# A change to a kernel

A Trainium2 kernel in Tile. Each change is traced through the code before it is run; then its result is given, and at the end why.

## The inputs

From the reference program:

~~~python
D_MODEL = 1024
BATCH = 1
SEQ = 256
DEPTH = 2
ATTN_HEADS = 8
ATTN_HEAD_DIM = 128
ATTN_WIDTH = ATTN_HEADS * ATTN_HEAD_DIM
MOBA_BLOCK = 256
MOBA_TOPK = 3
MOBA_QUERY_BLOCK = 32
SSM_HEADS = 16
SSM_HEAD_DIM = 64
SSM_WIDTH = SSM_HEADS * SSM_HEAD_DIM
SSM_GROUPS = 2
SSM_STATE = 128
SSM_CONV = 4
SSM_CHUNK = 128
SSM_CONV_CH = SSM_WIDTH + 2 * SSM_GROUPS * SSM_STATE
SGU_GROUPS = 8
SGU_GROUP_DIM = 128
SGU_WIDTH = SGU_GROUPS * SGU_GROUP_DIM
SGU_CHUNK = 128
N_BRANCHES = 3
FFN_HIDDEN = 2816
NORM_EPS = 1e-6
IN_SIZES = (ATTN_WIDTH, ATTN_WIDTH, ATTN_WIDTH, SSM_WIDTH, SSM_CONV_CH, SSM_HEADS,
            SGU_WIDTH, SGU_WIDTH, N_BRANCHES * D_MODEL)
IN_COLS = sum(IN_SIZES)
kernel_name = "hybrid_moba_ssd_gmlp_macaron_block"
F32 = jnp.float32
_drawn_inputs = setup_inputs
def setup_inputs(seed: int = 0) -> dict:
    key = jax.random.key(seed)
    ks = jax.random.split(key, 32)
    L = DEPTH
    def nrm(k, shape, scale):
        return jax.random.normal(k, shape, F32) * scale
    def gain(k, shape):
        return 1.0 + 0.05 * jax.random.normal(k, shape, F32)
    dt0 = jnp.exp(jax.random.uniform(ks[9], (L, SSM_HEADS), F32)
                  * (jnp.log(0.1) - jnp.log(0.001)) + jnp.log(0.001))
    return {
        "x": jax.random.normal(ks[0], (BATCH, SEQ, D_MODEL), F32),
        "ffn1_pre_g": gain(ks[1], (L, D_MODEL)),
        "ffn1_w_gu": nrm(ks[2], (L, D_MODEL, 2 * FFN_HIDDEN), D_MODEL ** -0.5),
        "ffn1_w_down": nrm(ks[3], (L, FFN_HIDDEN, D_MODEL), FFN_HIDDEN ** -0.5),
        "ffn1_post_g": gain(ks[4], (L, D_MODEL)),
        "mix_pre_g": gain(ks[5], (L, D_MODEL)),
        "w_in": nrm(ks[6], (L, D_MODEL, IN_COLS), D_MODEL ** -0.5),
        "conv_w": nrm(ks[7], (L, SSM_CONV, SSM_CONV_CH), SSM_CONV ** -0.5),
        "conv_b": nrm(ks[8], (L, SSM_CONV_CH), 0.02),
        "dt_bias": dt0 + jnp.log(-jnp.expm1(-dt0)),
        "a_log": jnp.log(jax.random.uniform(ks[10], (L, SSM_HEADS), F32, 1.0, 16.0)),
        "d_skip": gain(ks[11], (L, SSM_HEADS)),
        "ssm_norm_g": gain(ks[12], (L, SSM_WIDTH)),
        "sgu_ln_g": gain(ks[13], (L, SGU_WIDTH)),
        "sgu_ln_b": nrm(ks[14], (L, SGU_WIDTH), 0.02),
        "sgu_w": nrm(ks[15], (L, SGU_GROUPS, SGU_CHUNK, SGU_CHUNK), SGU_CHUNK ** -0.5),
        "sgu_b": gain(ks[16], (L, SGU_GROUPS, SGU_CHUNK)),
        "p_attn": nrm(ks[17], (L, ATTN_WIDTH, D_MODEL), ATTN_WIDTH ** -0.5),
        "p_ssm": nrm(ks[18], (L, SSM_WIDTH, D_MODEL), SSM_WIDTH ** -0.5),
        "p_sgu": nrm(ks[19], (L, SGU_WIDTH, D_MODEL), SGU_WIDTH ** -0.5),
        "w_out": nrm(ks[20], (L, D_MODEL, D_MODEL), D_MODEL ** -0.5),
        "mix_post_g": gain(ks[21], (L, D_MODEL)),
        "ffn2_pre_g": gain(ks[22], (L, D_MODEL)),
        "ffn2_w_gu": nrm(ks[23], (L, D_MODEL, 2 * FFN_HIDDEN), D_MODEL ** -0.5),
        "ffn2_w_down": nrm(ks[24], (L, FFN_HIDDEN, D_MODEL), FFN_HIDDEN ** -0.5),
        "ffn2_post_g": gain(ks[25], (L, D_MODEL)),
    }
def setup_inputs(seed=0):
    import zlib
    import numpy as np
    out = dict(_drawn_inputs(seed))
    spreads = {}
    factors = {'conv_b': 2.718, 'sgu_ln_g': 3.265, 'sgu_ln_b': 8.0}
    for name, (base, spread) in spreads.items():
        noise = np.random.default_rng([zlib.crc32(name.encode()), seed]).standard_normal(out[name].shape)
        drawn = base * np.exp(spread * noise) if base else spread * noise
        out[name] = __import__('jax').numpy.asarray(drawn.astype(out[name].dtype))
    for name, factor in factors.items():
        out[name] = (out[name] * factor).astype(out[name].dtype)
    return out
~~~

## The kernel

This version passes the check below. Parts that the changes do not touch are left out, as marked.

~~~python
from contextlib import ExitStack
import numpy as np
import concourse.bass as bass
import concourse.tile as tile
from concourse import mybir
from concourse._compat import with_exitstack
F32 = mybir.dt.float32
BF16 = mybir.dt.bfloat16
F32R = mybir.dt.float32r
AF = mybir.ActivationFunctionType
ALU = mybir.AluOpType
AX = mybir.AxisListType
P = 128
L = 2
S = 256
NT = S // P
D = 1024
KD = D // P
FF = 2816
KF = FF // P
NH = 8
HD = 128
SH = 16
SP = 64
SG = 2
CT = 12
EPS = 1e-6
NEG = -1e30
C_GELU = 0.7978845608028654
A_GELU = 0.044715
FCH = [512] * 5 + [256]
C_ID, C_TRI, C_MASK, C_DIST, C_FOLD, C_SEL, C_N = 0, 128, 256, 384, 640, 656, 664
G_F1, G_MX, G_F2, G_SSM, G_CW, G_CB, G_N = 0, 8, 16, 24, 32, 80, 92
RAW, SPLIT, HOLD, START, NEAR, PACE = 6, 11, 6, 2, 1, 0
B4, B2 = 12, 6
ACC, TR = 5, 3
W = {'gw': 6.5, 'tr': 0, 'parts': 0, 'sq': 1.3, 'lead': 3.9, 'sq2': 5.2, 'hh': 5.2, 'x0': 0.65, 'cv': 5.2, 'cs': 6.5, 'xs': 0, 'dt1': 2.6, 'dt2': 0, 'dt3': 5.2, 'cb': 2.6, 'w1': 1.3, 'w2': 5.2, 'ys': 3.9, 'qk': 3.9, 'vv': 0, 'qs': 0, 'ex': 0, 'p1': 10.4, 'p2': 0, 'p3': 3.9, 'ge': 0, 'ln': 10.4, 'sv': 0, 'yc': 9.1, 'mg': 3.9}
@with_exitstack
def trunk(ctx, tc, a):
    nc = tc.nc
    V, A, G, T = nc.vector, nc.scalar, nc.gpsimd, nc.tensor
    cst = ctx.enter_context(tc.tile_pool(name="cst", bufs=1))
    ring = ctx.enter_context(tc.tile_pool(name="ring", bufs=1))
    big = ctx.enter_context(tc.tile_pool(name="big", bufs=1))
    sm = ctx.enter_context(tc.tile_pool(name="sm", bufs=2))
    psum = ctx.enter_context(tc.tile_pool(name="psum", bufs=1, space=bass.MemoryType.PSUM))
    ctx.enter_context(tc.manual_schedule())
    def b4(name, shape=(P, 1024), dt=F32):
        return big.tile(list(shape), dt, name=name, tag="b4", bufs=B4)
    def b2(name, shape=(P, 512), dt=F32):
        return big.tile(list(shape), dt, name=name, tag="b2", bufs=B2)
    def acc(name):
        return psum.tile([P, 512], F32, name=name, tag="acc", bufs=ACC)
    def accs(name):
        slots = {}
        def dst(key, t):
            if (key, t) not in slots:
                slots[key, t] = acc(name)
            return slots[key, t]
        return slots, dst
    def tr(name):
        return psum.tile([P, 512], F32, name=name, tag="tr", bufs=TR)
    def small(name, n, dt=F32, bufs=2):
        return sm.tile([P, n], dt, name=name, tag=name, bufs=bufs)
    con = cst.tile([P, C_N], F32, name="con")
    par = cst.tile([P, L, G_N], F32, name="par")
    h = [cst.tile([P, D], F32, name=f"h{t}") for t in range(NT)]
    ident, tri, mask = (con[:, o:o + P] for o in (C_ID, C_TRI, C_MASK))
    alibi = [con[:, C_DIST + P:C_FOLD], con[:, C_DIST:C_FOLD]]
    hpar = cst.tile([P, L, 3, SH], F32, name="hpar")
    ones = cst.tile([P, P], F32, name="ones")
    V.memset(ones, 1.0)
    nhalf = cst.tile([P, 1], F32, name="nhalf")
    G.memset(nhalf, -0.5)
    fold = con[:2 * SH, C_FOLD:C_FOLD + SH]
    sel = cst.tile([P, 8], F32R, name="sel")
    def row(name, l, width=D):
        t = b4(f"row_{name}{l}")
        src = a[name]
        nc.sync.dma_start(t[:, :width], bass.AP(tensor=src.tensor, offset=src.offset + l * width,
                                                  ap=[[0, P], [1, width]]))
        return t
    tasks = []
    def spawn(g, wait=0):
        e = [g, wait, False]
        tasks.append(e)
        return e
    def step(e):
        try:
            e[1] = next(e[0]) or 0
        except StopIteration:
            e[2] = True
            tasks.remove(e)
    def tick(us):
        for e in list(tasks):
            if e[2]:
                continue
            e[1] -= us
            if e[1] <= 0:
                step(e)
    def finish(*es):
        for e in es:
            while not e[2]:
                step(e)
# ... lines 105 to 116 left out
    NB = len(blocks)
    raws, parts = {}, {}
    todo = []
    def load(i):
        if i < NB:
            raws[i] = ring.tile([P, 1024], F32, name="raw", tag="raw", bufs=RAW)
            nc.sync.dma_start(raws[i], blocks[i])
    def open_first():
        hi, lo = (ring.tile([P, 1024], F32R, name=n, tag=n, bufs=SPLIT) for n in ("whi", "wlo"))
        w = raws.pop(0)
        for o in (0, 512):
            c = slice(o, o + 512)
            A.copy(hi[:, c], w[:, c])
            V.tensor_tensor(lo[:, c], w[:, c], hi[:, c].bitcast(F32), op=ALU.subtract)
            parts[0] = (hi, lo)
            yield 0
        load(RAW)
    def split(i):
        if i >= NB:
            return
        hi = ring.tile([P, 1024], F32R, name="whi", tag="whi", bufs=SPLIT)
        lo = ring.tile([P, 1024], F32R, name="wlo", tag="wlo", bufs=SPLIT)
        w = raws.pop(i)
        A.copy(hi, w)
        V.tensor_tensor(lo, w, hi.bitcast(F32), op=ALU.subtract)
        parts[i] = (hi, lo)
        load(i + RAW)
    def done(i):
        del parts[i]
        todo.append(i + SPLIT)
    def need(i):
        while i not in parts:
            split(todo.pop(0))
    lead = [0]
    chains = [0]
    clock, paced = [0.0], [-9.0]
    def pump(us):
        clock[0] += us
        tick(us)
        if todo and clock[0] - paced[0] >= PACE and (chains[0] == 0 or todo[0] - lead[0] <= NEAR):
            paced[0] = clock[0]
            split(todo.pop(0))
    pos = [0]
    def unit(i, t, items, xh, xl, dst):
        hi, lo = parts[i]
        for k, off, n, key, first, last in items:
            o = dst(key, t)[:, :n]
            T.matmul(o, xh(k, t), hi[:, off:off + n], start=first, stop=False)
            T.matmul(o, xh(k, t), lo[:, off:off + n], start=False, stop=False)
            T.matmul(o, xl(k, t), hi[:, off:off + n], start=False, stop=last)
    def gemm(items, xh, xl, dst, head=0, tail=0, on_done=None, ends=False):
        n = len(items)
        i0 = pos[0]
        pos[0] += n
        order = [(j, t, items[j]) for j in range(head, n - tail) for t in range(NT)]
        def by_tile(lo, hi, ends=False):
            keys = sorted({it[3] for j in range(lo, hi) for it in items[j]})
            out = []
            for t in range(NT):
                if t == 0 or ends:
                    out += [(j, t, [it for it in items[j] if it[3] == key]) for key in keys for j in range(lo, hi)]
                else:
                    out += [(j, t, items[j]) for j in range(lo, hi)]
            return [p for p in out if p[2]]
        order = by_tile(0, head) + order + by_tile(n - tail, n, ends)
        final = {j: n_ for n_, (j, _, _) in enumerate(order)}
        for n_, (j, t, part) in enumerate(order):
            need(i0 + j)
            lead[0] = max(lead[0], i0 + j)
            unit(i0 + j, t, part, xh, xl, dst)
            if final[j] == n_:
                done(i0 + j)
            if on_done is not None:
                for it in part:
                    if it[5]:
                        on_done(it[3], t)
            pump(len(part) * 0.65 * part[0][2] / 512)
    def gemm_w(n, x, name, out):
        i0 = pos[0]
        pos[0] += n
        for j in range(n):
# ... lines 198 to 202 left out
            for k in range(KD):
# ... lines 204 to 212 left out
                if k % 4 == 3:
                    pump(1.39)
    def chunk(key, kt=KD, n=512):
        per = 1024 // n
        return [[(b * per + j, j * n, n, key, b * per + j == 0, b * per + j == kt - 1) for j in range(per)]
                for b in range(kt // per)]
    def rsqrt(ss, name, scale, eps=EPS, coef=1.0):
        ss = list(ss)
        v = small(name + "v", 1)
        G.tensor_scalar(v, ss[0], scale / coef ** 2, eps / coef ** 2, op0=ALU.mult, op1=ALU.add)
        if len(ss) > 1:
            G.tensor_scalar(v, ss[1], scale / coef ** 2, v, op0=ALU.mult, op1=ALU.add)
        r = small(name, 1, bufs=4)
        G.tensor_tensor(r, v, nhalf, op=ALU.pow)
        return r
    def sumsq(src, name):
        ss = small(name, 1, bufs=4)
        junk = b2("junk", (P, src.shape[-1]), BF16)
        A.activation(junk, src, AF.Square, accum_out=ss)
        return ss
    def halves(ps, hi, lo):
        p3 = ps.rearrange("p (k t) -> p k t", k=4)
        A.copy(hi, p3)
        V.tensor_tensor(lo, p3, hi.bitcast(F32), op=ALU.subtract)
    def to_parts(src, hi, lo, gcol=None, scale=None, cut=((0, 4), (4, 8)), gap=W["parts"], made=None):
        for k0, k1 in cut:
            m = k1 - k0
# ... lines 240 to 262 left out
    class XT:
        def __init__(self, name):
            self.hi, self.lo = {}, {}
            self.name = name
        def new(self, t):
            self.hi[t] = b4(f"{self.name}h{t}", (P, KD, P), F32R)
            self.lo[t] = b4(f"{self.name}l{t}", (P, KD, P), F32R)
            return self.hi[t], self.lo[t]
        def h(self, k, t):
            return self.hi[t][:, k, :]
        def l(self, k, t):
            return self.lo[t][:, k, :]
    class XW:
        def __init__(self):
            self.all = None
        def new(self, t):
            if self.all is None:
                self.all = big.tile([P, KD, 2 * NT, P], F32R, name="xw", tag="xw", bufs=1)
            return self.all[:, :, t, :], self.all[:, :, NT + t, :]
        def h(self, k, t):
            return self.all[:, k, t, :]
        def l(self, k, t):
            return self.all[:, k, NT + t, :]
    def pre(t, x, r2, gcol, cut, made):
        yield from to_parts(h[t], *x.new(t), gcol=gcol, cut=cut, gap=2.0, made=made)
        yield W["sq"]
        r2[t] = rsqrt([sumsq(h[t], "s2")], "r2", 1.0 / D)
    class After:
        def __init__(self, slots, nxt, factor=1.0):
            self.factor = factor
            nxt = (nxt[0](), *nxt[1:])
            self.slots, self.nxt, self.ready, self.tasks = slots, nxt, set(), {}
        def __call__(self, key, t):
            self.ready.add((key, t))
            if t not in self.tasks:
                self.tasks[t] = spawn(self.run(t, *self.nxt))
        def run(self, t, grow, coef, x, r2, gcol, out):
            ss, pg = [], []
            for q in range(2):
                while (q, t) not in self.ready:
                    yield 0
                ss.append(sumsq(self.slots[q, t], "s1"))
                g = b2("pg")
                V.tensor_tensor(g, self.slots[q, t], grow[:, q * 512:q * 512 + 512], op=ALU.mult)
                pg.append(g)
                if q == 1:
                    chains[0] += 1
            r = rsqrt(ss, "r1", 1.0 / (D * self.factor ** 2), coef=coef / self.factor)
            ends = out is not None and t == NT - 1
            wide = 256 if ends else 512
            for n, o in enumerate(range(0, D, wide)):
                c, g = slice(o, o + wide), pg[o // 512][:, o % 512:o % 512 + wide]
                if ends and n == 0:
                    A.activation(g, g, AF.Copy, scale=r)
                    G.tensor_tensor(h[t][:, c], g, h[t][:, c], op=ALU.add)
                else:
                    V.scalar_tensor_tensor(h[t][:, c], g, r, h[t][:, c], op0=ALU.mult, op1=ALU.add)
                if out is not None and not ends:
                    nc.sync.dma_start(out[t * P:(t + 1) * P, c], h[t][:, c])
            if ends:
                for q, o in ((nc.sync, 256), (nc.scalar, 512), (nc.sync, 768), (nc.scalar, 0)):
                    q.dma_start(out[t * P:(t + 1) * P, o:o + 256], h[t][:, o:o + 256])
            if out is None:
                yield W["lead"]
                yield from to_parts(h[t], *x.new(t), gcol=gcol)
            chains[0] -= 1
            if out is None:
                yield W["sq2"]
                r2[t] = rsqrt([sumsq(h[t], "s2")], "r2", 1.0 / D)
    def ffn(x, r2, nxt, head=HOLD):
        hT = {}
        es = {}
        def evac(c, t, g, u, w):
            s = b2("silu")
            A.activation(s[:, :w], g[:, :w], AF.Silu, scale=r2[t])
            while u() is None:
                yield 0
            hh = b2("hh")
            V.scalar_tensor_tensor(hh[:, :w], u()[:, :w], r2[t], s[:, :w], op0=ALU.mult, op1=ALU.mult)
            yield W["hh"]
            n = w // P
            pt = tr("htr")
            for j in range(n):
                T.transpose(pt[:, j * P:(j + 1) * P], hh[:, j * P:(j + 1) * P], ident)
            if c not in hT:
                new = b4 if n > 2 else b2
                hT[c] = (new("hTh", (P, NT, n, P), F32R), new("hTl", (P, NT, n, P), F32R))
            hi, lo = (z[:, t] for z in hT[c])
            p3 = pt[:, :w].rearrange("p (k t) -> p k t", k=n)
            A.copy(hi, p3)
            V.tensor_tensor(lo, p3, hi.bitcast(F32), op=ALU.subtract)
        def gated(c, w):
            slots, dst = accs("gu")
            full = {}
            def on_done(key, t):
                if key == 0:
                    es[c, t] = spawn(evac(c, t, slots[0, t], lambda: full.get(t), w))
                else:
                    full[t] = slots[1, t]
            gemm(chunk(0, n=w) + chunk(1, n=w), x.h, x.l, dst, head=head if c == 0 else 0, on_done=on_done)
        for c, w in enumerate(FCH):
            gated(c, w)
        items = [[(k, 512 * j, 512, j, k == 0, k == KF - 1) for j in range(2)] for k in range(KF)]
        def hx(i):
            def get(k, t):
                finish(es[k // 4, t])
                return hT[k // 4][i][:, t, k % 4, :]
            return get
        slots, dst = accs("dn")
        after = After(slots, nxt)
        gemm(items, hx(0), hx(1), dst, tail=HOLD, on_done=after, ends=nxt[-1] is not None)
        return after.tasks
    def dt_weights(l):
        raw = small("dtraw", KD * SH, bufs=1)
        nc.sync.dma_start(raw, a["wdt"][l])
        yield 26.0
        w = small("dtw", KD * 2 * SH, F32R, 1).rearrange("p (k n) -> p k n", k=KD)
        r3 = raw.rearrange("p (k n) -> p k n", k=KD)
        V.tensor_copy(w[:, :, :SH], r3)
        V.tensor_tensor(w[:, :, SH:], r3, w[:, :, :SH].bitcast(F32), op=ALU.subtract)
        wdt[l] = w
    wdt = {}
    def spatial_weights(l):
        ws = b4("wsp", (P, 8, P))
        nc.sync.dma_start(ws, a["sgw"][l].rearrange("g j i -> j g i"))
        sb = b4("sgub", (P, 8, P))
        src = a["sgu_b"]
        nc.sync.dma_start(sb.rearrange("p g i -> p (g i)"),
                          bass.AP(tensor=src.tensor, offset=src.offset + l * D, ap=[[0, P], [1, D]]))
        gb = row("sgu_ln_g", l), row("sgu_ln_b", l), sb
        yield W["gw"]
        V.tensor_tensor(ws, ws, tri[:, None, :].to_broadcast([P, 8, P]), op=ALU.mult)
        wsp[l] = ws, *gb
    wsp = {}
    def mixer(l, x, r2, nxt):
        pl = par[:, l, :]
        def project(name, head=0, nch=1):
            slots, dst = accs(name)
            items = []
            for c in range(nch):
                items += chunk(c)
            gemm(items, x.h, x.l, dst, head=head)
            return [[slots[c, t] for t in range(NT)] for c in range(nch)]
        halfr = {}
        rb = {}
        def factors():
            for t in range(NT):
                halfr[t] = small("halfr", 1, bufs=4)
                G.tensor_scalar(halfr[t], r2[t], 0.5, 0.0, op0=ALU.mult, op1=ALU.add)
        def factor_rows():
            ps = tr("rb")
            for t in range(NT):
                dg = b2("diag", (P, P))
                V.tensor_scalar(dg, ident, r2[t], None, op0=ALU.mult)
                T.matmul(ps[:, t * P:(t + 1) * P], ones, dg, start=True, stop=True)
            rb[0] = small("rb", S, bufs=1)
            A.copy(rb[0], ps[:, :S])
            yield 0
        def joined(o, parts, f=1.0):
            for j in range(4):
                while j not in parts:
                    yield 0
                ps = parts.pop(j)
                A.copy(o[:, j, :], ps[:, S:])
                V.tensor_tensor(o[:, j, :], ps[:, :S], o[:, j, :], op=ALU.add)
            finish(rows[0])
            V.scalar_tensor_tensor(o, o, f, rb[0][:, None, :].to_broadcast([P, 4, S]), op0=ALU.mult, op1=ALU.mult)
        def columns(name, task, *args):
            parts = {}
            e = spawn(task(*args, parts))
            gemm_w(4, x.x, name, parts)
            return e
        xs = {}
        bc = {}
        st = {}
        def conv(c, parts):
            xc = b4("xc", (P, 4, S))
            yield from joined(xc, parts)
            o = b4("conv", (P, 4, S))
            w = lambda j, k: pl[:, G_CW + 4 * (4 * c + j) + k:G_CW + 4 * (4 * c + j) + k + 1]
            for j in range(4):
                ct = 4 * c + j
                A.activation(o[:, j, :], xc[:, j, :], AF.Identity, scale=w(j, 3),
                             bias=pl[:, G_CB + ct:G_CB + ct + 1])
            for jj in (0, 2):
                for k in range(3):
                    s = 3 - k
                    for j in (jj, jj + 1):
                        V.scalar_tensor_tensor(o[:, j, s:], xc[:, j, :S - s], w(j, k), o[:, j, s:],
                                               op0=ALU.mult, op1=ALU.add)
                yield W["cv"]
            A.activation(o, o, AF.Silu)
            yield W["cs"]
            if c < 2:
                for t in range(NT):
                    if t not in xs:
                        xs[t] = b4(f"xs{t}")
                    pt = tr("xstr")
                    for j in range(4):
                        T.transpose(pt[:, j * P:(j + 1) * P], o[:, j, t * P:(t + 1) * P], ident)
                    A.copy(xs[t][:, 512 * c:512 * c + 512], pt)
                    yield W["xs"]
            else:
                bc["T"] = o
                pt = tr("btr")
# ... lines 468 to 471 left out
        def dt_task(wdt):
# ... lines 473 to 511 left out
            ea = small("ea", SH, bufs=1)
            A.activation(ea, hpar[:, l, 1, :], AF.Exp)
            dta = small("dta", n, bufs=1)
            d3 = lambda q: q.rearrange("p (t h) -> p t h", t=NT)
            V.scalar_tensor_tensor(d3(dta), d3(dt), -1.0, ea[:, None, :].to_broadcast([P, NT, SH]),
                                   op0=ALU.mult, op1=ALU.mult)
            dtg = small("dtg", 4 * 40, bufs=1)
            G.memset(dtg, 0.0)
            d4 = dtg.rearrange("p (j r) -> p j r", j=4)
            for o in (0, 32):
                V.tensor_copy(d4[:, :, o:o + 8], dta.rearrange("p (g j) -> p j g", j=4))
            yield W["dt3"]
            pr = tr("acsT")
            for j in range(4):
                T.matmul(pr[:40, j * P:(j + 1) * P], d4[:, j, :], tri, start=True, stop=True)
            sums = b2("acsr", (P, 512), F32R)
            G.memset(sums.bitcast(F32), 0.0)
            A.copy(sums[:40, :], pr[:40, :])
            V.tensor_tensor(sums[32:40, :], pr[32:40, :], sums[32:40, :].bitcast(F32), op=ALU.subtract)
            pa = tr("acs")
            T.matmul(pa[:, 0:n], tri, dta, start=True, stop=True)
            T.matmul(pa[:, n:n + SH], ones, dta[:, 0:SH], start=True, stop=True)
            nacs = small("nacs", n, bufs=1)
            V.tensor_scalar(nacs, pa[:, 0:n], -1.0, None, op0=ALU.mult)
            eac = small("eac", SH, bufs=1)
            A.activation(eac, pa[:, SH:n], AF.Exp)
            dec = small("dec", SH, bufs=1)
            V.tensor_tensor(dec, pa[:, n:n + SH], nacs[:, 0:SH], op=ALU.add)
            A.activation(dec, dec, AF.Exp)
            V.tensor_tensor(dec, dec, dt[:, 0:SH], op=ALU.mult)
            st.update(dt=dt, sums=sums, nacs=nacs, eac=eac, dec=dec)
        zs = {}
        def z_evac(c, ps):
            for t in range(NT):
                if t not in zs:
                    zs[t] = b4(f"zs{t}")
                A.activation(zs[t][:, 512 * c:512 * c + 512], ps[t], AF.Silu,
                             scale=r2[t])
            yield 0
        h3 = lambda q, n=SH: q.rearrange("p (h e) -> p h e", h=n)
        def ssd(ysx, rs):
            bT = lambda g, t: bc["T"][:, g, t * P:(t + 1) * P]
            cT = lambda g, t: bc["T"][:, 2 + g, t * P:(t + 1) * P]
            pc = tr("cb")
            for t in range(NT):
                for g in range(SG):
                    T.matmul(pc[:, (2 * t + g) * P:(2 * t + g + 1) * P], bT(g, t), cT(g, t), start=True, stop=True)
            cb = b2("cbt")
            A.copy(cb, pc)
            xw = b4("xw")
            V.tensor_tensor(h3(xw), h3(xs[0]), st["dec"][:, :, None].to_broadcast([P, SH, SP]), op=ALU.mult)
            yield W["cb"]
            xdt, y = {}, {}
            def scaled(t):
                y[t] = b4(f"y{t}")
                V.tensor_tensor(h3(y[t]), h3(xs[t]), hpar[:, l, 2, :, None].to_broadcast([P, SH, SP]),
                                op=ALU.mult)
                xdt[t] = xs[t]
                V.tensor_tensor(h3(xdt[t]), h3(xs[t]),
                                st["dt"][:, t * SH:(t + 1) * SH, None].to_broadcast([P, SH, SP]), op=ALU.mult)
            ws = {}
            def weights(t, q):
                pb = tr("seg")
                g = t * 4 + q
                T.matmul(pb, sel[:, g:g + 1].to_broadcast([P, P]), st["sums"], start=True, stop=True)
                w = b2("ssw", (P, 4, P))
                V.tensor_tensor(w, pb.rearrange("p (h i) -> p h i", h=4),
                                mask[:, None, :].to_broadcast([P, 4, P]), op=ALU.add)
                for j in range(4):
                    c = t * SH + q * 4 + j
                    A.activation(w[:, j, :], w[:, j, :], AF.Exp, bias=st["nacs"][:, c:c + 1])
                cc = 2 * t + q // 2
                V.tensor_tensor(w, w, cb[:, None, cc * P:(cc + 1) * P].to_broadcast([P, 4, P]), op=ALU.mult)
                ws[t, q] = w
            state = b4("state")
            for t in range(NT):
                for g in range(SG):
                    weights(t, 2 * g)
                    if g == 0:
                        scaled(t)
                    yield W["w1"]
                    weights(t, 2 * g + 1)
                    if t == 0:
                        pst = tr("state")
                        T.matmul(pst, bc["b"][:, g * P:(g + 1) * P], xw[:, 512 * g:512 * g + 512],
                                 start=True, stop=True)
                        A.copy(state[:, 512 * g:512 * g + 512], pst)
                    yield W["w2"]
                    c = slice(512 * g, 512 * g + 512)
                    py = tr("yd")
                    for q in (2 * g, 2 * g + 1):
                        for j in range(4):
                            hh = q * 4 + j
                            T.matmul(py[:, (hh - 8 * g) * SP:(hh - 8 * g + 1) * SP], ws[t, q][:, j, :],
                                     xdt[t][:, hh * SP:(hh + 1) * SP], start=True, stop=True)
                        ws.pop((t, q))
                    V.tensor_tensor(y[t][:, c], py, y[t][:, c], op=ALU.add)
                    if t == 1:
                        po = tr("yo")
                        T.matmul(po, cT(g, 1), state[:, c], start=True, stop=True)
                        tmp = b2("yo")
                        V.tensor_tensor(h3(tmp, 8), h3(po, 8),
                                        st["eac"][:, 8 * g:8 * g + 8, None].to_broadcast([P, 8, SP]), op=ALU.mult)
                        V.tensor_tensor(y[t][:, c], y[t][:, c], tmp, op=ALU.add)
                    V.tensor_tensor(y[t][:, c], y[t][:, c], zs[t][:, c], op=ALU.mult)
                rs[t] = rsqrt([sumsq(y[t], "sy")], "rs", 1.0 / D)
                yield W["ys"]
                yield from to_parts(y[t], *ysx.new(t), gcol=pl[:, G_SSM:G_SSM + 8])
        qk = {}
        def qk_evac(which, c, parts):
            qk[which, c] = b4(f"{which}T", (P, 4, S))
            yield from joined(qk[which, c], parts, float(HD) ** -0.5 if which == "q" else 1.0)
        vv = {}
        def v_evac(c, ps):
            for t in range(NT):
                if t not in vv:
                    vv[t] = b4(f"v{t}")
                A.activation(vv[t][:, 512 * c:512 * c + 512], ps[t], AF.Copy, scale=r2[t])
            yield W["vv"]
        def attention(yax, free):
            for t in range(NT):
                while t and not free:
                    yield 0
                n = (t + 1) * P
                per = 512 // n
                sc = {}
                mx = small("mx", NH)
                for g in range(2):
                    sc[g] = (b4 if t else b2)("sc", (P, 4, n))
                    for u in range(0, 4, per):
                        ps = tr("qk")
                        for j in range(per):
                            hh = u + j
                            T.matmul(ps[:, j * n:(j + 1) * n], qk["q", g][:, hh, t * P:(t + 1) * P],
                                     qk["k", g][:, hh, 0:n], start=True, stop=True)
                        for j in range(per):
                            hh = u + j
                            V.scalar_tensor_tensor(sc[g][:, hh, :], alibi[t], 2.0 ** -(4 * g + hh + 1),
                                                   ps[:, j * n:(j + 1) * n], op0=ALU.mult, op1=ALU.add)
                        yield W["qs"]
                    V.reduce_max(mx[:, 4 * g:4 * g + 4], sc[g], axis=AX.X)
                nmx = small("nmx", NH)
                V.tensor_scalar(nmx, mx, -1.0, None, op0=ALU.mult)
                den = small("den", NH)
                for g in range(2):
                    for j in range(4):
                        c = slice(4 * g + j, 4 * g + j + 1)
                        A.activation(sc[g][:, j, :], sc[g][:, j, :], AF.Exp, bias=nmx[:, c], accum_out=den[:, c])
                    yield W["ex"]
                rden = small("rden", NH)
                V.reciprocal(rden, den)
                for g in range(2):
                    V.tensor_tensor(sc[g], sc[g], rden[:, 4 * g:4 * g + 4, None].to_broadcast([P, 4, n]), op=ALU.mult)
                hi, lo = yax.new(t)
                for g in range(2):
                    yield W["p1"]
                    pts = {}
                    for k in range(t + 1):
                        pt = tr("ptr")
                        for j in range(4):
                            T.transpose(pt[:, j * P:(j + 1) * P], sc[g][:, j, k * P:(k + 1) * P], ident)
                        pts[k] = b2("pT", (P, 4, P))
                        A.copy(pts[k], pt.rearrange("p (h q) -> p h q", h=4))
                        yield W["p2"]
                    yield W["p3"]
                    po = tr("pv")
                    for j in range(4):
                        hh = 4 * g + j
                        for k in range(t + 1):
                            T.matmul(po[:, j * P:(j + 1) * P], vv[k][:, hh * HD:(hh + 1) * HD], pts[k][:, j, :],
                                     start=k == 0, stop=k == t)
                    halves(po, hi[:, 4 * g:4 * g + 4, :], lo[:, 4 * g:4 * g + 4, :])
        uu, vg = {}, {}
        def gelu_evac(store, name, c, ps):
            for t in range(NT):
# ... lines 687 to 696 left out
                yield W["ge"]
        def gelu_columns(store, c, parts):
            o = store[c] = b4("u", (P, 4, S))
            yield from joined(o, parts)
            x2 = b4("gu2", (P, 4, S))
            A.activation(x2, o, AF.Square)
            V.scalar_tensor_tensor(x2, x2, 1.0 / A_GELU, o, op0=ALU.add, op1=ALU.mult)
            A.activation(x2, x2, AF.Tanh, scale=C_GELU * A_GELU)
            yield W["ge"]
            V.scalar_tensor_tensor(o, x2, 1.0, o, op0=ALU.add, op1=ALU.mult)
        def spatial_norm():
            ws, lng, lnb, sb = wsp[l]
            for t in range(NT):
                bs = small("bs", 12)
                for q in range(2):
                    V.bn_stats(bs[:, 6 * q:6 * q + 6], vg[t][:, 512 * q:512 * q + 512])
                mv = small("mv", 2)
                V.bn_aggr(mv, bs)
                rv = rsqrt([mv[:, 1:2]], "rv", 1.0, eps=4 * EPS)
                V.scalar_tensor_tensor(vg[t], vg[t], mv[:, 0:1], lng, op0=ALU.subtract, op1=ALU.mult)
                V.scalar_tensor_tensor(vg[t], vg[t], rv, lnb, op0=ALU.mult, op1=ALU.add)
                yield W["ln"]
        def sgu(ycx):
            ws, sb = wsp[l][0], wsp[l][3]
            for t in range(NT):
                hi, lo = ycx.new(t)
                for q in range(2):
# ... lines 724 to 733 left out
                    V.tensor_tensor(lo[:, g4, :], v, hi[:, g4, :].bitcast(F32), op=ALU.subtract)
                    yield W["sv"]
                yield W["yc"]
        merged = {}
        def gate_evac(store, c, ps, rs):
            for t in range(NT):
                g = b2("gate")
                A.activation(g, ps[t], AF.Tanh, scale=halfr[t])
                if rs is not None:
                    V.tensor_scalar(g, g, 1.0, None, op0=ALU.add)
                store[c, t] = g
            yield 0
        def merge(t, slots, ready, store, rs, then=None):
            if rs is not None:
                merged[t] = b4(f"merged{t}")
            for c in range(2):
                while (c, t) not in ready:
                    yield 0
                o = merged[t][:, 512 * c:512 * c + 512]
                p1, g = slots[c, t], store[c, t]
                if rs is not None:
                    V.scalar_tensor_tensor(o, p1, rs[t], g, op0=ALU.mult, op1=ALU.mult)
                else:
                    V.scalar_tensor_tensor(g, g, 1.0, p1, op0=ALU.add, op1=ALU.mult)
                    V.tensor_tensor(o, o, g, op=ALU.add)
            yield 0
            if then is not None:
                yield W["mg"]
                yield from to_parts(merged[t], *then.new(t))
        def branch(bx, rs, need, then=None):
            store = {}
            es = []
            for c in range(2):
                [ps] = project("gate")
                es.append(spawn(gate_evac(store, c, ps, rs)))
            finish(*need)
            finish(*es)
            slots, dst = accs("br")
            ready, out = set(), {}
            def on_done(key, t):
                ready.add((key, t))
                if t not in out:
                    out[t] = spawn(merge(t, slots, ready, store, rs, then))
            gemm(chunk(0) + chunk(1), bx.h, bx.l, dst, tail=8 if then is not None else 0, on_done=on_done)
            return out
        ysx, yax, ycx, mx = XT("ys"), XT("ya"), XT("yc"), XT("mg")
        rs = {}
        ze = [spawn(z_evac(c, ps)) for c, ps in enumerate(project("z", head=HOLD, nch=2))]
        factors()
        rows = [spawn(factor_rows(), wait=5.2)]
        dte = spawn(dt_task(wdt[l]))
        cv = [columns("xbc", conv, c) for c in range(3)]
        finish(*ze)
        at = [columns("q", qk_evac, "q", c) for c in range(2)]
        finish(*cv, dte)
        ss = spawn(ssd(ysx, rs))
        for c in range(2):
            at.append(columns("k", qk_evac, "k", c))
        for c in range(2):
            at.append(spawn(v_evac(c, project("v")[0])))
        finish(*at)
        free = []
        att = spawn(attention(yax, free))
        b0 = branch(ysx, rs, [ss])
        free.append(True)
        gl = []
        for c in range(2):
            gl.append(spawn(gelu_evac(vg, "vg", c, project("vg")[0])))
        b1 = branch(yax, None, [att, *b0.values()])
        gw = spawn(spatial_weights(l))
        finish(*gl)
        gl = [columns("u", gelu_columns, uu, 0)]
        finish(gw)
        sn = spawn(spatial_norm())
        gl.append(columns("u", gelu_columns, uu, 1))
        finish(*gl, sn)
        sg = spawn(sgu(ycx), wait=5.2)
        b2_ = branch(ycx, None, [sg, *b1.values()], then=mx)
        ready = set()
        def mh(k, t):
            if t not in ready:
                finish(b2_[t])
                ready.add(t)
            return mx.h(k, t)
        slots, dst = accs("wo")
        after = After(slots, nxt, factor=2.0)
        gemm(chunk(0) + chunk(1), mh, mx.l, dst, head=8, on_done=after)
        return after.tasks
    g1 = par[:, 0, G_F1:G_F1 + 8]
    nc.sync.dma_start(h[0][:, :256], a["x"][:P, :256])
    nc.scalar.dma_start(ident, a["con"][:, C_ID:C_ID + P])
    raws[0] = ring.tile([P, 1024], F32, name="raw", tag="raw", bufs=RAW)
    nc.sync.dma_start(raws[0][:, :512], blocks[0][:, :512])
# ... lines 827 to 839 left out
    nc.sync.dma_start(hpar, bass.AP(tensor=a["hpar"].tensor, offset=a["hpar"].offset,
                                    ap=[[0, P], [1, L * 3 * SH]]))
    idle = tr("warm")
    def warm(n):
        for _ in range(n):
            T.matmul(idle[:, :64], ones, ones[:, :64], start=True, stop=True)
    warm(5)
    x, r2 = XW(), {}
    cuts = [((0, 2), (2, 4), (4, 8)), ((0, 4), (4, 8))]
    made = [set(), set()]
    first = [spawn(pre(t, x, r2, g1, cuts[t], made[t]), wait=t) for t in range(NT)]
    opening = spawn(open_first())
    step(first[0])
# ... lines 853 to 858 left out
    def opened(k, t):
        while k not in made[t]:
            step(first[t])
    x = guarded(x, opened)
    for l in range(L):
        def stage(name, coef, gpre, l=l):
            nx, nr = XW(), {}
            return nx, nr, (lambda: row(name, l), coef, nx, nr, gpre, a["out"] if gpre is None else None)
        nx, nr, nxt = stage("ffn1_post_g", 0.5, par[:, l, G_MX:G_MX + 8])
        dtw = spawn(dt_weights(l))
        tail = ffn(x, r2, nxt, head=HOLD if l else START)
        finish(dtw)
        x, r2 = guarded(nx, gate_on(tail, finish)), nr
        nx, nr, nxt = stage("mix_post_g", 1.0, par[:, l, G_F2:G_F2 + 8])
        tail = mixer(l, x, r2, nxt)
        x, r2 = guarded(nx, gate_on(tail, finish)), nr
        last = l == L - 1
        nx, nr, nxt = stage("ffn2_post_g", 0.5, None if last else par[:, l + 1, G_F1:G_F1 + 8])
        tail = ffn(x, r2, nxt)
        if last:
            finish(*tail.values())
        else:
            x, r2 = guarded(nx, gate_on(tail, finish)), nr
def gate_on(tail, finish):
    seen = set()
    def wait(k, t):
        if t not in seen:
            finish(tail[t])
            seen.add(t)
    return wait
class guarded:
    def __init__(self, x, wait):
        self.x, self.wait = x, wait
    def h(self, k, t):
        self.wait(k, t)
        return self.x.h(k, t)
    def l(self, k, t):
        return self.x.l(k, t)
def _chunks(w, n=512):
    lay, k, cols = w.shape
    per = 1024 // n
    v = w.reshape(lay, k // (per * P), per, P, cols // n, n).transpose(0, 4, 1, 3, 2, 5)
    return v.reshape(lay, cols // n, k // (per * P), P, 1024)
def _gated(w):
    parts = []
    c0 = 0
    for n in FCH:
        for half in (0, FF):
            parts.append(_chunks(w[:, :, half + c0:half + c0 + n], n)[:, 0])
        c0 += n
    return np.ascontiguousarray(np.concatenate(parts, axis=1))
def _constants():
    i = np.arange(P)
    con = np.zeros((P, C_N), np.float32)
    con[:, C_ID:C_ID + P] = np.eye(P)
    con[:, C_TRI:C_TRI + P] = i[:, None] <= i[None, :]
    con[:, C_MASK:C_MASK + P] = np.where(i[:, None] <= i[None, :], 0.0, NEG)
    q, k = P + i[:, None], np.arange(S)[None, :]
    con[:, C_DIST:C_FOLD] = np.where(k <= q, k - q, NEG)
    con[:2 * SH, C_FOLD:C_FOLD + SH] = np.tile(np.eye(SH), (2, 1))
    con[:8, C_SEL:C_SEL + 8] = con[32:40, C_SEL:C_SEL + 8] = np.eye(8)
    return con
def _arrays(i):
    f = {k: np.ascontiguousarray(v, dtype=np.float32) for k, v in i.items()}
    w = f["w_in"]
    cut = np.cumsum([0, 1024, 1024, 1024, 1024, 1536, 16, 1024, 1024, 1024, 1024, 1024])
    q, k, v, z, xbc, dt, u, vg, g0, g1, g2 = (w[:, :, s:e] for s, e in zip(cut[:-1], cut[1:]))
    order = [z, (xbc,), (q,), (k,), v, g1, f["p_ssm"], vg, g0, f["p_attn"], (u,), g2, f["p_sgu"], f["w_out"]]
    mix = [(_chunks(m[0], P) if isinstance(m, tuple) else _chunks(m)).reshape(L, -1, P, 1024) for m in order]
    col = lambda m: m.reshape(L, -1, P).transpose(0, 2, 1)
    par = np.concatenate(
        [col(f["ffn1_pre_g"]), col(f["mix_pre_g"]), col(f["ffn2_pre_g"]), col(f["ssm_norm_g"]),
         f["conv_w"].reshape(L, 4, CT, P).transpose(0, 3, 2, 1).reshape(L, P, 48),
         col(f["conv_b"])], axis=2)
    return {
        "x": f["x"].reshape(S, D),
        "con": _constants(),
        "par": par.transpose(1, 0, 2),
        "hpar": np.stack([f["dt_bias"], f["a_log"], f["d_skip"]], axis=1),
        "gu1": _gated(f["ffn1_w_gu"]),
        "dn1": f["ffn1_w_down"].reshape(L, KF, P, D),
        "gu2": _gated(f["ffn2_w_gu"]),
        "dn2": f["ffn2_w_down"].reshape(L, KF, P, D),
        "mix": np.concatenate(mix, axis=1),
        "wdt": dt.reshape(L, KD, P, SH).transpose(0, 2, 1, 3).reshape(L, P, KD * SH),
        "sgw": f["sgu_w"].transpose(0, 1, 3, 2),
# ... lines 945 to 951 left out
def kernel(**inputs):
# ... lines 953 to 956 left out
    for name, v in _arrays(inputs).items():
        v = np.ascontiguousarray(v)
        arrays[f"in_{name}"] = v
        a[name] = nc.dram_tensor(f"in_{name}", v.shape, mybir.dt.from_np(v.dtype), kind="ExternalInput").ap()
    a["out"] = nc.dram_tensor("out_0", (S, D), F32, kind="ExternalOutput").ap()
# ... lines 962 to 966 left out
~~~

## The check

Each version is built for the chip and then run in the instruction-level simulator with its race detector on. The run must end, and the outputs must be finite and agree with the reference within bounds. A version can fail by a data race, a semaphore race, a deadlock, NaN or inf, wrong values, a read of memory that it has not written, or a refusal by the build. The simulator fills memory that was never written with NaN and refuses most reads of bytes that still belong to an earlier tile. Tile gives a tile its slot at its first write; tiles of one tag take their slots in the order in which the code first writes them, while other ready work may be reordered; a deadlock over slots is found when the kernel is built. The race detector takes semaphore waits and drains, with what follows from them, as order. Queue order serves between TensorE's matmuls and transposes, except in the row-tile case below; on another engine it does not order a compute instruction's write after an earlier compute instruction's read, whatever the distance. It also counts as data races, when nothing orders them, two engines on one PSUM bank and 32-partition quadrant, reads included; two matmuls from different row tiles of one tiling mode into one bank and quadrant; and two Pool instructions in which different Q7 cores both read or both write the same 16 partitions, the cores being counted from each operand's start partition. A wait on an engine's compute instruction covers its earlier compute instructions. Most reads of SBUF or PSUM bytes last written under another tensor's name are refused, padding included.

## Change 1, to the kernel above

~~~diff
--- before.py
+++ after.py
@@ -34,7 +34,7 @@
 RAW, SPLIT, HOLD, START, NEAR, PACE = 6, 11, 6, 2, 1, 0
 B4, B2 = 12, 6
 ACC, TR = 5, 3
-W = {'gw': 6.5, 'tr': 0, 'parts': 0, 'sq': 1.3, 'lead': 3.9, 'sq2': 5.2, 'hh': 5.2, 'x0': 0.65, 'cv': 5.2, 'cs': 6.5, 'xs': 0, 'dt1': 2.6, 'dt2': 0, 'dt3': 5.2, 'cb': 2.6, 'w1': 1.3, 'w2': 5.2, 'ys': 3.9, 'qk': 3.9, 'vv': 0, 'qs': 0, 'ex': 0, 'p1': 10.4, 'p2': 0, 'p3': 3.9, 'ge': 0, 'ln': 10.4, 'sv': 0, 'yc': 9.1, 'mg': 3.9}
+W = {'gw': 6.5, 'tr': 0, 'parts': 0, 'sq': 1.3, 'lead': 3.9, 'sq2': 5.2, 'hh': 5.2, 'x0': 0.65, 'cv': 5.2, 'cs': 6.5, 'xs': 0, 'dt1': 2.6, 'dt2': 0, 'dt3': 5.2, 'cb': 2.6, 'w1': 2.6, 'w2': 6.5, 'ys': 3.9, 'qk': 3.9, 'vv': 0, 'qs': 0, 'ex': 0, 'p1': 10.4, 'p2': 0, 'p3': 3.9, 'ge': 0, 'ln': 10.4, 'sv': 0, 'yc': 9.1, 'mg': 3.9}
 @with_exitstack
 def trunk(ctx, tc, a):
     nc = tc.nc
@@ -332,40 +332,47 @@
     def ffn(x, r2, nxt, head=HOLD):
         hT = {}
         es = {}
-        def evac(c, t, g, u, w):
-            s = b2("silu")
-            A.activation(s[:, :w], g[:, :w], AF.Silu, scale=r2[t])
-            while u() is None:
-                yield 0
-            hh = b2("hh")
-            V.scalar_tensor_tensor(hh[:, :w], u()[:, :w], r2[t], s[:, :w], op0=ALU.mult, op1=ALU.mult)
+        def evac(c, w, gate, up):
+            silu, hh = {}, {}
+            for t in range(NT):
+                while gate(t) is None:
+                    yield 0
+                silu[t] = b2("silu")
+                A.activation(silu[t][:, :w], gate(t), AF.Silu, scale=r2[t])
+            for t in range(NT):
+                while up(t) is None:
+                    yield 0
+                hh[t] = b2("hh")
+                V.scalar_tensor_tensor(hh[t][:, :w], up(t), r2[t], silu[t][:, :w], op0=ALU.mult, op1=ALU.mult)
             yield W["hh"]
             n = w // P
-            pt = tr("htr")
-            for j in range(n):
-                T.transpose(pt[:, j * P:(j + 1) * P], hh[:, j * P:(j + 1) * P], ident)
-            if c not in hT:
-                new = b4 if n > 2 else b2
-                hT[c] = (new("hTh", (P, NT, n, P), F32R), new("hTl", (P, NT, n, P), F32R))
-            hi, lo = (z[:, t] for z in hT[c])
-            p3 = pt[:, :w].rearrange("p (k t) -> p k t", k=n)
-            A.copy(hi, p3)
-            V.tensor_tensor(lo, p3, hi.bitcast(F32), op=ALU.subtract)
+            pt = {}
+            for t in range(NT):
+                pt[t] = tr("htr")
+                for j in range(n):
+                    T.transpose(pt[t][:, j * P:(j + 1) * P], hh[t][:, j * P:(j + 1) * P], ident)
+            new = b4 if n > 2 else b2
+            hT[c] = (new("hTh", (P, NT, n, P), F32R), new("hTl", (P, NT, n, P), F32R))
+            for t in range(NT):
+                hi, lo = (z[:, t] for z in hT[c])
+                p3 = pt[t][:, :w].rearrange("p (k t) -> p k t", k=n)
+                A.copy(hi, p3)
+                V.tensor_tensor(lo, p3, hi.bitcast(F32), op=ALU.subtract)
         def gated(c, w):
             slots, dst = accs("gu")
-            full = {}
-            def on_done(key, t):
-                if key == 0:
-                    es[c, t] = spawn(evac(c, t, slots[0, t], lambda: full.get(t), w))
-                else:
-                    full[t] = slots[1, t]
-            gemm(chunk(0, n=w) + chunk(1, n=w), x.h, x.l, dst, head=head if c == 0 else 0, on_done=on_done)
+            full = set()
+            def part(key, o):
+                return lambda t: slots[key, t][:, o:o + w] if (key, t) in full else None
+            halves_ = 2 if w == 512 else 1
+            items = [b for key in range(halves_) for b in chunk(key)]
+            es[c] = spawn(evac(c, w, part(0, 0), part(1, 0) if halves_ == 2 else part(0, w)))
+            gemm(items, x.h, x.l, dst, head=head if c == 0 else 0, on_done=lambda key, t: full.add((key, t)))
         for c, w in enumerate(FCH):
             gated(c, w)
         items = [[(k, 512 * j, 512, j, k == 0, k == KF - 1) for j in range(2)] for k in range(KF)]
         def hx(i):
             def get(k, t):
-                finish(es[k // 4, t])
+                finish(es[k // 4])
                 return hT[k // 4][i][:, t, k % 4, :]
             return get
         slots, dst = accs("dn")
@@ -410,11 +417,14 @@
                 halfr[t] = small("halfr", 1, bufs=4)
                 G.tensor_scalar(halfr[t], r2[t], 0.5, 0.0, op0=ALU.mult, op1=ALU.add)
         def factor_rows():
+            dg = []
+            for t in range(NT):
+                dg.append(b2("diag", (P, P)))
+                V.tensor_scalar(dg[t], ident, r2[t], None, op0=ALU.mult)
+            yield 3.9
             ps = tr("rb")
             for t in range(NT):
-                dg = b2("diag", (P, P))
-                V.tensor_scalar(dg, ident, r2[t], None, op0=ALU.mult)
-                T.matmul(ps[:, t * P:(t + 1) * P], ones, dg, start=True, stop=True)
+                T.matmul(ps[:, t * P:(t + 1) * P], ones, dg[t], start=True, stop=True)
             rb[0] = small("rb", S, bufs=1)
             A.copy(rb[0], ps[:, :S])
             yield 0
@@ -557,7 +567,8 @@
                 for g in range(SG):
                     T.matmul(pc[:, (2 * t + g) * P:(2 * t + g + 1) * P], bT(g, t), cT(g, t), start=True, stop=True)
             cb = b2("cbt")
-            A.copy(cb, pc)
+            V.tensor_tensor(cb.rearrange("p (c i) -> p c i", c=4), pc.rearrange("p (c i) -> p c i", c=4),
+                            tri[:, None, :].to_broadcast([P, 4, P]), op=ALU.mult)
             xw = b4("xw")
             V.tensor_tensor(h3(xw), h3(xs[0]), st["dec"][:, :, None].to_broadcast([P, SH, SP]), op=ALU.mult)
             yield W["cb"]
@@ -575,11 +586,11 @@
                 g = t * 4 + q
                 T.matmul(pb, sel[:, g:g + 1].to_broadcast([P, P]), st["sums"], start=True, stop=True)
                 w = b2("ssw", (P, 4, P))
-                V.tensor_tensor(w, pb.rearrange("p (h i) -> p h i", h=4),
-                                mask[:, None, :].to_broadcast([P, 4, P]), op=ALU.add)
                 for j in range(4):
                     c = t * SH + q * 4 + j
-                    A.activation(w[:, j, :], w[:, j, :], AF.Exp, bias=st["nacs"][:, c:c + 1])
+                    V.tensor_scalar(w[:, j, :], pb[:, j * P:(j + 1) * P], st["nacs"][:, c:c + 1], 0.0,
+                                    op0=ALU.add, op1=ALU.min)
+                A.activation(w, w, AF.Exp)
                 cc = 2 * t + q // 2
                 V.tensor_tensor(w, w, cb[:, None, cc * P:(cc + 1) * P].to_broadcast([P, 4, P]), op=ALU.mult)
                 ws[t, q] = w
@@ -590,12 +601,12 @@
                     if g == 0:
                         scaled(t)
                     yield W["w1"]
-                    weights(t, 2 * g + 1)
                     if t == 0:
                         pst = tr("state")
                         T.matmul(pst, bc["b"][:, g * P:(g + 1) * P], xw[:, 512 * g:512 * g + 512],
                                  start=True, stop=True)
                         A.copy(state[:, 512 * g:512 * g + 512], pst)
+                    weights(t, 2 * g + 1)
                     yield W["w2"]
                     c = slice(512 * g, 512 * g + 512)
                     py = tr("yd")
@@ -780,7 +791,7 @@
         rs = {}
         ze = [spawn(z_evac(c, ps)) for c, ps in enumerate(project("z", head=HOLD, nch=2))]
         factors()
-        rows = [spawn(factor_rows(), wait=5.2)]
+        rows = [spawn(factor_rows(), wait=1.3)]
         dte = spawn(dt_task(wdt[l]))
         cv = [columns("xbc", conv, c) for c in range(3)]
         finish(*ze)
@@ -903,8 +914,10 @@
     parts = []
     c0 = 0
     for n in FCH:
-        for half in (0, FF):
-            parts.append(_chunks(w[:, :, half + c0:half + c0 + n], n)[:, 0])
+        halves = [w[:, :, half + c0:half + c0 + n] for half in (0, FF)]
+        if 2 * n == 512:
+            halves = [np.concatenate(halves, axis=2)]
+        parts += [_chunks(m)[:, 0] for m in halves]
         c0 += n
     return np.ascontiguousarray(np.concatenate(parts, axis=1))
 def _constants():
~~~

### Trace

**Step 1, inventory.**
- `W`: `w1` 1.3 to 2.6, `w2` 5.2 to 6.5. Emission times of `ssd` move; tags `b2`, `tr`.
- `ffn`: one `evac` per chunk instead of one per chunk and t. It holds two `silu`, two `hh` (b2, 6 slots) and two `htr` (tr, 3 banks). The 256-wide chunk puts gate and up in one `acc` bank.
- `factor_rows`: both `diag` tiles first, a yield of 3.9, then the matmuls.
- `ssd`: `cb` is written by Vector as `pc` times `tri`; `weights` drops `mask`, adds `nacs` and clamps at 0 on Vector, then one Exp; `weights(t, 2*g+1)` follows the state matmul.
- `rows` wait 5.2 to 1.3.
- `_gated`: gate and up of the last chunk are concatenated into 512 columns.

**Step 2, host layout of the last chunk.** Does the block order still match the gemm? For n=256, `np.concatenate(halves, axis=2)` gives 512 columns, gate in 0:256 and up in 256:512. `_chunks(m)` has per=2 and yields 1024/256 = 4 blocks. Before, per=4 gave 2 blocks for each half, also 4. The total stays 5*8+4 = 44. The kernel uses `chunk(0)`: b=0..3, k=2b+j, offset 512j, first at k=0, last at k=7. `part(0, 0)` takes columns 0:256 and `part(0, w)` takes 256:512. The columns agree. The code building `blocks` is left out, but the array shape is unchanged.

**Step 3, gating of reads.** Could `evac` read an unfinished bank? `part` returns None unless `(key, t) in full`, and `full.add` comes from `on_done`, called after the unit with `it[5]` true. For c=1: the (3,0) unit adds (0,0), and the pump after it steps `evac`, which emits `silu[0]`; after (3,1) it emits `silu[1]`; after (7,0), `hh[0]`; after (7,1), `hh[1]`. `yield 0` leaves the task due at every pump. In the 512-wide chunks `r2[t]` is looked up in the same pump as before, and the tasks that set it stand earlier in the list. Closed by the `full` test.

**Step 4, acc slots.** Five banks. A 512 chunk takes four. The next chunk takes the fifth with (0,0), then needs a release for (0,1): the reader of the old (0,0) is `silu[0]`, already emitted, and `hh[1]` came out in the last pump of the old gemm. For c=5 two banks are taken; after (3,1) one tick emits `silu[1]`, `hh[0]`, `hh[1]`. The down gemm then finds every earlier reader emitted.

**Step 5, two engines on one bank in chunk 5.** Scalar reads gate and Vector reads up in the same bank. The PSUM page of the Trainium skill counts read against read as a collision. The Vector instruction for t also reads `silu[t][:, :w]`, which that Scalar instruction writes, so it must wait for its completion. The other t is another bank. The true data dependence orders them.

**Step 6, b2 and tr in ffn.** Peak before `hh[0]` releases `silu[0]`: silu0, silu1, hh0 = 3. Then hh0 and hh1 stay for 5.2, about five pumps; the next chunk's gate is ready only at its seventh. In chunk 5, hTh and hTl are b2 as before, allocated after the transposes reading hh were emitted. During the down gemm, hT 2, pg of both t, junk: as before, at most six. The two `htr` banks are written and read with no yield between, so at most one foreign tr tile fits beside them and three banks suffice. `hx` calls `finish(es[k // 4])`, keys 0..5, each stored by `gated`. `hT[c]` is set once there, before `hT[k // 4]` is read.

**Step 7, factor_rows.** `r2` of both tiles exists: `factors()` has just read both. Two `diag` tiles live across a yield, among few b2 tiles at that time. `joined` calls `finish(rows[0])` before `rb[0]` is read, so an early or late matmul makes no difference.

**Step 8, mask arithmetic.** `tri` is 1 where partition ≤ free index, exactly where `mask` was 0. Valid entries have exponent acs[i] minus acs[j]; `dta` is dt times minus exp, negative, so the sum is at most 0 up to rounding and `min` with 0.0 changes nothing material. Invalid entries become at most exp(0) = 1 and meet a `cb` of 0. `cb` is finite, so no 0 times inf arises. All four blocks get `tri` through the `c=4` view. Nothing is lost.

**Step 9, operand legality.** `V.tensor_tensor(cb..., pc..., tri...)` has one PSUM input. `V.tensor_scalar` reads `pb` in PSUM, with a [P,1] SBUF column of `nacs` and an immediate; the output is fp32 SBUF. Exp over `w` in place is a plain full-tile activation. `nacs` is written in `dt_task`, which `finish(*cv, dte)` completes before `ssd` is spawned. `tri` was already read by `dt_task`.

**Step 10, does the later ssd overfill b2?** This is the serious question: gate tiles stay live until `merge`, attention holds two `sc` for t=0, and ssd holds `sums`, `cb` and two `ssw`. All eight at once would stop the build. Pumps are counted from the spawn of `ss`: k columns give 16 (two per j, four j, twice), v 16, gate c0 pumps 33 to 40, gate c1 41 to 48. ssd: cb at 1; weights(0,0) at 3; (0,1) at 5; (0,2) at 10; (0,3) at 12; end of t=0 at 17; `ys` to 20; `to_parts` is partly left out, taken as up to four pumps, to 24. weights(1,0) at 24, (1,1) at 26, (1,2) at 32, (1,3) at 34, last yd at 40.

Attention allocates `sc` at 33 and 34. At 34 ssd steps first: sums, cb, ssw, sc g0 and the new ssw make 5. Afterwards sums and cb have no pending reader, so ssw 2 plus sc 2 = 4. `tmp` and `junk` at 40 fit, since the ssw readers come before them. Gate c0 is emitted at 41: 2 plus sc 2 = 4. Trouble needs weights(1,3) later than about 41, a margin near seven pumps.

**Step 11, gates of c1.** `finish(*need)` runs ssd to its end before `finish(*es)` emits the second pair. Attention then has sc g1 and one pT: 4+2 = 6. Attention's timing does not depend on ssd, so this peak does not move.

**Step 12, moved weights call.** `pst` is written and copied before `pb` is taken, with no yield between; tr does not grow. At t=0: sums, cb, two ssw and perhaps `bc["b"]` (left out) make at most 5. `ws[t, q]` is still written before `py` reads it.

**Step 13, weighing.** No fault was found. The riskiest new access is the shared gate/up bank, closed by `hh` reading `silu[t]`; next is the b2 count under a later ssd, closed by the pump count with margin, apart from the unseen yields of `to_parts`. The forecast is that the version should pass.

Verdict before the run: it passes the check (chance of passing: 87 in 100).

### Result

The version deadlocked.

~~~text
DeadlockException: Deadlock detected!
Tile v1_2952 (needed by I-2953, InstActivation from kernel.py::640) is waiting for a slot of tag 'b4' of pool 'big' (bufs=12); all of that tag's slots are held by conv_2295, kT_2558, kT_2685, qT_2321, qT_2442, state_2584, v0_2950, xs1_2259, y1_2907, ysh0_2860, ysl0_2861, zs1_1841.
Tile raw_2965 (needed by I-2966, InstDMACopy from kernel.py::123) is waiting for a slot of tag 'raw' (without tag= or offset=, a tile's tag is its name) of pool 'ring' (bufs=6); all of that tag's slots are held by raw_2782, raw_2808, raw_2846, raw_2875, raw_2914, raw_2941.
Tile seg_3040 (needed by I-3041, InstMatmult from kernel.py::587) is waiting for a slot of tag 'tr' of pool 'psum' (bufs=3); all of that tag's slots are held by seg_3013, yd_2997, yo_3007.
If the tiles on a line above must be live at the same time, raise bufs= for their tag or give some of them another tag.
  line 975, in kernel: with tile.TileContext(nc) as tc:
~~~

## Trying a fix

`v1_2952` needs a thirteenth `b4` slot. The twelve holders include `state_2584`, `conv_2295` and `xs1_2259`, whose last readers are the g=1 `yd` and `yo` matmuls of t=1. Those need `weights(1,3)`. Scalar waits at `v1`, so later `split` copies and then Vector's subtractions stop; `yd_2997`, `yo_3007` and `seg_3013` keep all `tr` banks and `seg_3040` cannot start. `v_evac(0)` comes at pump 25. With `w1` 2.6 and `w2` 6.5, `weights(1,3)` comes near pump 31; with 1.3 and 5.2 likely by 25, before it. The `W` line set this off; step 10 counted `b2`, not `b4`. The repair tried here is to emit those weights first. Restoring both waits does so; one alone leaves them late, and a longer `v_evac` wait would also hold `acc` banks and barely reach.

~~~diff
--- before.py
+++ after.py
@@ -35,5 +35,5 @@
 B4, B2 = 12, 6
 ACC, TR = 5, 3
-W = {'gw': 6.5, 'tr': 0, 'parts': 0, 'sq': 1.3, 'lead': 3.9, 'sq2': 5.2, 'hh': 5.2, 'x0': 0.65, 'cv': 5.2, 'cs': 6.5, 'xs': 0, 'dt1': 2.6, 'dt2': 0, 'dt3': 5.2, 'cb': 2.6, 'w1': 2.6, 'w2': 6.5, 'ys': 3.9, 'qk': 3.9, 'vv': 0, 'qs': 0, 'ex': 0, 'p1': 10.4, 'p2': 0, 'p3': 3.9, 'ge': 0, 'ln': 10.4, 'sv': 0, 'yc': 9.1, 'mg': 3.9}
+W = {'gw': 6.5, 'tr': 0, 'parts': 0, 'sq': 1.3, 'lead': 3.9, 'sq2': 5.2, 'hh': 5.2, 'x0': 0.65, 'cv': 5.2, 'cs': 6.5, 'xs': 0, 'dt1': 2.6, 'dt2': 0, 'dt3': 5.2, 'cb': 2.6, 'w1': 1.3, 'w2': 5.2, 'ys': 3.9, 'qk': 3.9, 'vv': 0, 'qs': 0, 'ex': 0, 'p1': 10.4, 'p2': 0, 'p3': 3.9, 'ge': 0, 'ln': 10.4, 'sv': 0, 'yc': 9.1, 'mg': 3.9}
 @with_exitstack
 def trunk(ctx, tc, a):
~~~

The two waits return `ssd` to the emission steps of the version that passed, so the g=1 weights of t=1 precede `v_evac(0)` and the tensor engine can release `state`, `conv` and `xs1`. The moved state matmul stays inside the same step. No slot or space total grows. The remaining risk is a second fault in the merged `evac`, the shared gate bank or the clamped exponent that the early stop hid; the trace's counts there stand. Chance of passing: 88 in 100.

The patched version passed the check.

The run confirms that the two restored waits end the deadlock and that no second fault shows; that one wait alone would fail was not run, and nor was the patched version on a chip. The patch cures the fault. It gives up the later `w1` and `w2` of the change and keeps the rest. The pump figures near 31 and 25 rest in part on `to_parts`, whose yields are left out.

## Why change 1 failed

Two rules decide the case. The check's text gives the first: tiles of one tag are first written in code order. The second, that a waiting first write holds back later work on its engine, is inferred from `tc.manual_schedule()` and fits the tiles that the message lists: the numbers of `seg_3013` and `seg_3040` place the g=1 weights of t=1 after `v1_2952`. More tiles than slots is harmless while the freeing instructions need nothing behind the waiting one. Before the change the g=1 Exps of t=1 likely stood ahead of the v evacuation on Scalar, so TensorE could free the slots.

On a chip. The build stops while the instructions are being ordered, so no program exists and nothing reaches a chip.

The trace in hindsight. Step 10 went wrong: it asked "does the later ssd overfill b2?" and never counted `b4`. Step 1 had already narrowed the `W` change to "tags `b2`, `tr`", though `y`, `xs`, `zs`, `state`, `vv` and the `XT` parts are all `b4`.

Its own pump count would have shown the danger. Two k columns fill pumps 1 to 16 and the first v chunk 17 to 24, so `v_evac` of c=0 runs at 25, while the same step put `weights(1,2)` at 32. With the old delays that count moves `weights(1,3)` from 34 to about 27 with four pumps for `to_parts`, and to about 25 with two. At 25 `ssd` stands before `v_evac` in `tasks`, so its Exps are emitted first; that the patched version passes fits the shorter `to_parts`. The "margin near seven pumps" was a margin for `b2` alone.

Step 12 holds: the moved call does not make tr grow. Step 13 weighed only the shared bank and b2, and left out the tag that filled.

To carry over. When a change delays a task that runs beside others under a fixed issue order, count every tag the task holds. At each new tile's first write, check whether the instructions that free a slot need later work on the engine that would be waiting.
